# A change to a kernel

A Trainium2 kernel in raw Bass. Each change is traced through the code before it is run; then its result is given, and at the end why.

## The inputs

From the reference program:

~~~python
D_MODEL = 1024
BATCH = 1
SEQ = 1024
DEPTH = 1
D_MIX = D_MODEL
N_BRANCH = 3
LRU_HEADS = 4
LRU_BLOCK = D_MIX // LRU_HEADS
LRU_CONV_WIDTH = 4
LRU_C = 8.0
HGRN_HEADS = 8
HGRN_DK = D_MIX // HGRN_HEADS
HGRN_DV = D_MIX // HGRN_HEADS
HGRN_CHUNK = 64
GATE_CLIP = 30.0
CONF_WIDTH = 31
MEM_LEN = 256
XA_HEADS = 4
XA_HEAD_DIM = D_MODEL // XA_HEADS
D_FF = 4 * D_MODEL
EPS = 1e-6
IN_SPLIT_SIZES = (D_MIX, D_MIX,
                  D_MIX, D_MIX, D_MIX, D_MIX,
                  D_MIX, D_MIX,
                  N_BRANCH * D_MODEL)
N_IN = sum(IN_SPLIT_SIZES)
kernel_name = "hybrid_rglru_hgrn2_conformer_block"
~~~

The reference program's inputs, by name, type and shape:

~~~text
x: float32 [1, 1024, 1024]
mem: float32 [1, 256, 1024]
hgrn_lower_bounds: float32 [1, 1024]
norm_pre_mix: float32 [1, 1024]
norm_post_mix: float32 [1, 1024]
w_in: float32 [1, 1024, 11264]
lru_conv_w: float32 [1, 4, 1024]
lru_conv_b: float32 [1, 1024]
lru_wx: float32 [1, 4, 256, 256]
lru_bx: float32 [1, 1024]
lru_wa: float32 [1, 4, 256, 256]
lru_ba: float32 [1, 1024]
lru_lambda: float32 [1, 1024]
hgrn_norm_g: float32 [1, 128]
conf_dw_w: float32 [1, 31, 1024]
conf_dw_b: float32 [1, 1024]
conf_ln_g: float32 [1, 1024]
conf_ln_b: float32 [1, 1024]
w_branch: float32 [1, 3, 1024, 1024]
w_mix_out: float32 [1, 1024, 1024]
norm_pre_xa: float32 [1, 1024]
norm_post_xa: float32 [1, 1024]
mem_norm_g: float32 [1, 1024]
xa_wq: float32 [1, 1024, 1024]
xa_wkv: float32 [1, 1024, 2048]
xa_wo: float32 [1, 1024, 1024]
norm_pre_mlp: float32 [1, 1024]
norm_post_mlp: float32 [1, 1024]
mlp_w1: float32 [1, 1024, 4096]
mlp_w2: float32 [1, 4096, 1024]
~~~

## The kernel

This version passes the check below. Parts that the changes do not touch are left out, as marked.

~~~python
from contextlib import ExitStack
import concourse.bass as bass
from concourse import mybir
F32 = mybir.dt.float32
F32R = mybir.dt.float32r
U8 = mybir.dt.uint8
ACT = mybir.ActivationFunctionType
ALU = mybir.AluOpType
AX_X = mybir.AxisListType.X
P = 128
D = 1024
T = 1024
M = 256
KB = D // P
HALF = T // 2
CHUNK = 128
NCH = T // CHUNK
LEVELS = 7
# ... lines 19 to 28 left out
(G_PRE_MIX, G_POST_MIX, G_PRE_XA, G_POST_XA, G_PRE_MLP, G_POST_MLP, G_MEM, HLB, LRU_B, LRU_BX,
 LRU_BA, LRU_LAM, HG_G, CONF_B, CONF_G, CONF_LB) = range(16)
# ... lines 31 to 59 left out
    def at(self, ins):
        ins.then_inc(self.sem, 1)
        self.k += 1
        return self.base + self.k
# ... lines 64 to 66 left out
        self.per, self.start, self.before = per, start, self.base + self.k
# ... lines 68 to 78 left out
def build(nc, xT, memT, wall, lru_gates, params, masks, ident_in, out):
    with ExitStack() as ctx:
        def sem(name):
            return ctx.enter_context(nc.semaphore(name))
# ... lines 83 to 85 left out
        def at(name, offset, shape, dt=F32):
            return nc.alloc_sbuf_tensor_at(name, shape, dt, offset=origin + offset)
        ROW = T * 4
        HROW = HALF * 4
        ident = at("ident", 0, [P, P])
        ones = at("ones", 512, [P, P])
        lvmask = at("lvmask", 1024, [P, LEVELS, CHUNK // 2], U8)
        par = at("par", 1472, [P, KB, NP])
        der = at("der", 1472 + 4 * KB * NP, [P, 16, KB])
        small = at("small", 1472 + 4 * KB * NP + 512, [P, 16])
        WGT = 1472 + 4 * KB * NP + 512 + 64
        w_raw = at("w_raw", WGT, [P, 2, KB, P])
        w_hi = at("w_hi", WGT + 2 * ROW, [P, 2, KB, P], F32R)
        w_lo = at("w_lo", WGT + 4 * ROW, [P, 2, KB, P], F32R)
        w_kv = at("w_kv", WGT + 2 * ROW, [P, 4, KB, P])
        KV_SLOT = (0, 2, 1, 3)
        M0 = N_CONF // 2
        HT = WGT + 6 * ROW
        h_hi = at("h_hi", HT, [P, KB, T], F32R)
        h_lo = at("h_lo", HT + KB * ROW, [P, KB, T], F32R)
        xsq = at("xsq", HT + 14 * ROW, [P, 2, T])
        CONV = HT + 16 * ROW
        PAD = CW - 1
        UB = (T + PAD + 2) * 4
        ub = [at(f"ub{p}", CONV + p * UB, [P, T + PAD]) for p in range(2)]
        sigb = at("sigb", CONV + 2 * UB, [P, T])
        cout = at("cout", CONV + 2 * UB + 3 * ROW, [P, T])
        gbuf = at("gbuf", CONV + 2 * UB + 4 * ROW, [P, T])
        cmu = at("cmu", CONV + 2 * UB + 5 * ROW, [P, T])
        crs = at("crs", CONV + 2 * UB + 6 * ROW, [P, T])
        ARENA = CONV + 2 * UB + 7 * ROW
        kv_sb = [at(f"kv{i}", CONV + 2 * i * ROW, s, F32R) for i, s in
                 enumerate(([P, KB, M], [P, KB, M], [P, MT, D], [P, MT, D]))]
        macc = [at(f"macc{h}", CONV + h * 4 * ROW, [P, KB, HALF]) for h in range(2)]
        gst = [at(f"gst{i}", ARENA + (18 + i) * ROW, [P, 2, HALF]) for i in range(2)]
        cdev = at("cdev", HT + 8 * ROW, [P, KB, T])
        assert 5 * ROW <= 2 * UB + 3 * ROW
        xx = [at(f"xx{h}", CONV + h * 4 * ROW, [P, KB, HALF]) for h in range(2)]
        sqm = at("sqm", ARENA - ROW, [P, 2, HALF])
        mask_f = at("mask_f", ARENA + 19 * ROW, [P, LEVELS, CHUNK // 2])
        x_sb = at("x_sb", ARENA, [P, KB, T])
        mem = at("mem", ARENA + 8 * ROW, [P, KB, M])
        mem_g = at("mem_g", ARENA + 10 * ROW, [P, KB, M])
        k_t = at("k_t", ARENA + 12 * ROW, [P, 2, M])
        m_rt = at("m_rt", ARENA + 12 * ROW + 2 * M * 4, [P, MT])
        m_id = at("m_id", ARENA + 13 * ROW, [P, MT, P])
        mem_sq = at("mem_sq", ARENA + 14 * ROW, [P, KB, M])
        x_acc = at("x_acc", ARENA + 16 * ROW, [P, T])
        x_r = at("x_r", ARENA + 17 * ROW, [P, T])
        m_acc = at("m_acc", ARENA + 18 * ROW, [P, M])
        m_r = at("m_r", ARENA + 18 * ROW + 1024, [P, M])
        ht = at("ht", ARENA + 14 * ROW, [P, 2, T])
        LXB = (T + 2 * LW) * 4
        lxb = [at(f"lxb{p}", ARENA + p * LXB, [P, T + LW - 1]) for p in range(2)]
        L = ARENA + 2 * LXB
        lxc = at("lxc", L, [P, 2, T])
        lxc_hi = at("lxc_hi", L + 2 * ROW, [P, 2, T], F32R)
        lxc_lo = at("lxc_lo", L + 4 * ROW, [P, 2, T], F32R)
        ltanh = at("ltanh", L + 2 * ROW, [P, 2, T])
        ldec = at("ldec", L + 4 * ROW, [P, 2, T])
        lg_raw = at("lg_raw", L + 6 * ROW, [P, 2, 2, 2 * P])
        lg_hi = at("lg_hi", L + 7 * ROW, [P, 2, 2, 2 * P], F32R)
        lg_lo = at("lg_lo", L + 8 * ROW, [P, 2, 2, 2 * P], F32R)
        lgx = at("lgx", L + 9 * ROW, [P, 2, T])
        lga = at("lga", L + 11 * ROW, [P, 2, T])
        lsq = at("lsq", L + 13 * ROW, [P, 2, T])
        lgel = at("lgel", L + 15 * ROW, [P, 2, T])
        TOP = L + 17 * ROW
        assert origin + TOP <= nc.sbuf_usable_end, (origin + TOP, nc.sbuf_usable_end)
        names = ("zc", "sp", "sn", "f", "b", "k", "q", "qp2", "kp0", "kp1", "vt", "vtok", "gg", "attn",
                 "kr", "krt", "qpf", "state", "osq")
# ... lines 157 to 163 stand in the diff
        hg["oc"] = at("hg_oc", CONV + 2 * UB + ROW, [P, T])
        hg["rt"] = at("hg_rt", CONV + 2 * UB + 2 * ROW, [P, T])
        yb_hi = [at(f"yb_hi{s}", ARENA + s * 8 * ROW, [P, KB, HALF], F32R) for s in range(2)]
        yb_lo = [at(f"yb_lo{s}", ARENA + s * 8 * ROW + 4 * ROW, [P, KB, HALF], F32R) for s in range(2)]
        yst = [at(f"yst{i}", ARENA + (16 + i) * ROW, [P, 2, HALF]) for i in range(2)]
        xs = at("xs", ARENA + 16 * ROW, [P, 2, HALF])
        nt = at("nt", ARENA + 17 * ROW, [P, 2, HALF])
        nacc = [at(f"nacc{h}", ARENA + 18 * ROW + h * HROW, [P, HALF]) for h in range(2)]
        rn = [at(f"rn{h}", ARENA + 19 * ROW + h * HROW, [P, HALF]) for h in range(2)]
        assert origin + ARENA + 20 * ROW <= nc.sbuf_usable_end, (origin + ARENA + 20 * ROW, nc.sbuf_usable_end)
        hx_hi = [at(f"hx_hi{h}", HT + h * 8 * ROW, [P, KB, HALF], F32R) for h in range(2)]
        hx_lo = [at(f"hx_lo{h}", HT + h * 8 * ROW + 4 * ROW, [P, KB, HALF], F32R) for h in range(2)]
        kh, kl = (at(f"k_{s}", HT + 2 * i * ROW, [P, KB, M], F32R) for i, s in enumerate(("hi", "lo")))
        vh, vl = (at(f"v_{s}", HT + (4 + 2 * i) * ROW, [P, MT, D], F32R) for i, s in enumerate(("hi", "lo")))
        prob = [at(f"prob{i}", HT + (8 + i) * ROW, [P, ST, M]) for i in range(2)]
        pt_hi = at("pt_hi", HT + 10 * ROW, [P, MT, HALF], F32R)
        pt_lo = at("pt_lo", HT + 11 * ROW, [P, MT, HALF], F32R)
        ps = [ctx.enter_context(nc.psum_tensor(f"ps{u}", [P, T], F32)) for u in range(2)]
        xa = ctx.enter_context(nc.psum_tensor("xa", [P, T], F32))
        xb = ctx.enter_context(nc.psum_tensor("xb", [P, T], F32))
        cacc = [xa, xb]
        def key_bank(n):
            return ps[n % 2][:, n // 2 % 2 * HALF:n // 2 % 2 * HALF + M]
        spare = [ps[u][:, HALF:] for u in range(2)]
        stat = [xa[:, h * HALF:(h + 1) * HALF] for h in range(2)]
        def half_bank(u, r):
            return ps[u][:, r * HALF:(r + 1) * HALF]
        def dram(name, shape, dt=F32):
            return nc.dram_tensor(name, shape, dt, kind="Internal").ap()
        kv_d = [dram(f"kv_d{i}", [P, 2 * T]) for i in range(4)]
        glu_d = dram("glu_d", [KB // 2, P, T])
        conv_d = dram("conv_d", [KB, P, T])
        lru_d = dram("lru_d", [KB, P, T])
        hgrn_d = dram("hgrn_d", [KB, P, T])
        gate_d = dram("gate_d", [3 * KB, P, T])
        x_d = dram("x_d", [D, T])
        branch_d = (lru_d, hgrn_d, conv_d)
        def half_pair(d, t, h):
            return d[bass.ds(t, 2), :, h * HALF:(h + 1) * HALF].rearrange("t p n -> p t n")
        def rows_pair(d, j, h):
            return d[2 * j * P:(2 * j + 2) * P, h * HALF:(h + 1) * HALF].rearrange("(t p) n -> p t n", p=P)
        def pc(c, j):
            return par[:, bass.ds(c, 1), j]
        eps = small[:, 15:16]
        def one(d, t):
            return d[bass.ds(t, 1)].rearrange("t p n -> p (t n)")
        par_in, ident_loaded, mask_in, mem_in = sem("par_in"), sem("ident_loaded"), sem("mask_in"), sems("mem_in")
        x_in = sems("x_in")
        w_loaded = sems("w_loaded")
        kvw_loaded = sems("kvw_loaded", 4)
        k_scaled = sem("k_scaled")
        w_split = sem("w_split")
        w_high = sem("w_high")
        mm_done = sem("mm_done")
        evac = sems("evac")
        dve_step, act_step = sem("dve_step"), sem("act_step")
        exps_ready = sem("exps_ready")
        consts_ready = sem("consts_ready")
        mem_sq_done, mem_acc_done, mem_stat, mem_rt = sem("mem_sq_done"), sem("mem_acc_done"), sem("mem_stat"), sem("mem_rt")
        mem_scaled, mem_normed = sem("mem_scaled"), sem("mem_normed")
        kv_hi_done, kv_stored = sem("kv_hi_done"), sem("kv_stored")
        xsq_done, xacc_done, x_stat, x_rt = sem("xsq_done"), sem("xacc_done"), sem("x_stat"), sem("x_rt")
        h_normed, h_hi_done, h_split = sem("h_normed"), sem("h_hi_done"), sem("h_split")
        conv_done, conv_stored, glu_stored, glu_loaded = sem("conv_done"), sem("conv_stored"), sem("glu_stored"), sems("glu_loaded")
        lg_loaded, lg_split, xc_ready, xc_hi_done, lru_split = (sem(s) for s in ("lg_loaded", "lg_split", "xc_ready", "xc_hi_done", "lru_split"))
        lmm_done, lgate_done, la_ready, ldec_done, lm_ready, lmult_done, ylru_ready = (
            sem(s) for s in ("lmm_done", "lgate_done", "la_ready", "ldec_done", "lm_ready", "lmult_done", "ylru_ready"))
        ylru_stored = sem("ylru_stored")
        hsig, hsigq, hsigg, diag_done, lv_ready, lv_done, lv_free = (
            sem(s) for s in ("hsig", "hsigq", "hsigg", "diag_done", "lv_ready", "lv_done", "lv_free"))
        vtr_done, vtok_done, kr_ready, ktr_done, krt_done, ds_done, state_ready = (
            sem(s) for s in ("vtr_done", "vtok_done", "kr_ready", "ktr_done", "krt_done", "ds_done", "state_ready"))
        out_done, osq_done, oc_done, hstat_done, hrt_done, hy_ready, hy_stored, hy_free = (
            sem(s) for s in ("out_done", "osq_done", "oc_done", "hstat_done", "hrt_done", "hy_ready", "hy_stored", "hy_free"))
# ... lines 238 to 257 left out
        def _(pe):
# ... lines 259 to 269 left out
            def half_of(u, n):
                cols = slice(n * HALF, (n + 1) * HALF)
                return product(u, ps[u][:, cols], h_hi, h_lo, cols)
# ... lines 273 to 283 left out
                    for r in range(2):
                        half_pair(2 * i + r, r, hi, lo)
            def keys_tile(n):
                slot = KV_SLOT[n % 4]
                pe.wait_ge(kvw_loaded[slot], 16 * (n // 4 + 1))
                if n >= 4:
                    pe.wait_ge(evac[n % 2], n // 2 - 1)
                for k in range(KB):
                    if n == 0 and k % 4 == 0:
                        pe.wait_ge(mem_scaled, k // 4 + 1)
                    mm = nc.tensor.matmul(key_bank(n), w_kv[:, slot, k], mem_g[:, k], start=k == 0, stop=k == KB - 1)
                mm.then_inc(mm_done, 1)
            def values_tile(n):
                slot, group, pair = KV_SLOT[n % 4], (n - KB) // 4, n % 4
                pe.wait_ge(kvw_loaded[slot], 16 * (n // 4 + 1))
                for mt in range(MT):
                    if n == KB:
                        pe.wait_ge(evac[mt], KB // 2)
                    for k in range(2):
                        mm = nc.tensor.matmul(ps[mt][:, group * HALF:(group + 1) * HALF],
                                              mem_g[:, 2 * pair + k, mt * P:(mt + 1) * P],
                                              w_kv[:, slot, 4 * k:4 * k + 4].rearrange("p a n -> p (a n)"),
                                              start=pair == 0 and k == 0, stop=pair == 3 and k == 1)
                mm.then_inc(mm_done, 1)
            keys_tile(0)
            pe.wait_ge(mem_acc_done, 1)
            nc.tensor.matmul(xa[:, 0:M], ones[:], m_acc[:], start=True, stop=True).then_inc(mem_stat, 1)
            for n in range(1, KB):
                keys_tile(n)
            pe.wait_ge(xacc_done, KB)
            for n in range(2):
                cols = slice(n * HALF, (n + 1) * HALF)
                mm = nc.tensor.matmul(xb[:, cols], ones[:], x_acc[:, cols], start=True, stop=True)
            mm.then_inc(x_stat, 1)
            for n in range(KB, 2 * KB):
                values_tile(n)
            pe.wait_ge(h_split, KB)
            with pe.Fori(N_CONF // 2, N_LRU // 2) as m:
                full_tile(m, 0)
                full_tile(m, 1)
            with pe.Fori(0, KB // 2) as b:
                m = N_LRU // 2 + 2 * b
                for q in range(3):
                    full_tile(m + q // 2, q % 2)
                take(m + 1, 1)
                half_of(1, 0)
                pe.wait_ge(lg_split, b + 1)
                pe.wait_ge(lru_split, 2 * b + 2)
                for p in range(2):
                    for g, acc in enumerate((xa, xb)):
                        if p:
                            pe.wait_ge(lgate_done, 4 * b + g + 1)
                        for n in range(2):
                            cols = slice(n * HALF, (n + 1) * HALF)
                            for k in range(2):
                                w = slice(p * P, (p + 1) * P)
                                mm = mm3(acc[:, cols], lg_hi[:, g, k, w], lg_lo[:, g, k, w],
                                         lxc_hi[:, k, cols], lxc_lo[:, k, cols], k == 0, k == 1)
                        mm.then_inc(lmm_done, 1)
                half_of(1, 1).then_inc(mm_done, 1)
            def per_chunk(n, product):
                for c in range(n):
                    mm = product(c, slice(c * CHUNK, (c + 1) * CHUNK))
                return mm
            def level(h, l):
                pe.wait_ge(lv_ready, LEVELS * h + l)
                pe.wait_ge(lv_free, (LEVELS + 1) * h + max(l - 1, 1))
                keys = hg["k"] if l == 1 else hg[f"kp{l % 2}"]
                for c in range(NCH):
# ... lines 353 to 359 stand in the diff
                pe.wait_ge(vtok_done, h)
                per_chunk(NCH - 1, lambda c, ch: nc.tensor.transpose(xa[:, ch], hg["kr"][:, ch], ident[:])).then_inc(ktr_done, 1)
            def chunk_states(h):
                pe.wait_ge(krt_done, h)
                per_chunk(NCH - 1, lambda c, ch: nc.tensor.matmul(
                    xa[:, ch], hg["krt"][:, ch], hg["vtok"][:, ch], start=True, stop=True)).then_inc(ds_done, 1)
            def head_output(h):
                pe.wait_ge(lv_free, (LEVELS + 1) * h)
                pe.wait_ge(state_ready, h)
                def product(c, ch):
                    mm = nc.tensor.matmul(xb[:, ch], hg["vtok"][:, ch], hg["attn"][:, ch], start=True, stop=c == 0)
                    if c:
                        before = slice((c - 1) * CHUNK, c * CHUNK)
                        mm = nc.tensor.matmul(xb[:, ch], hg["state"][:, before], hg["qpf"][:, ch], start=False, stop=True)
                    return mm
                per_chunk(NCH, product).then_inc(out_done, 1)
            def head_stat(h):
                pe.wait_ge(osq_done, h)
                for n in range(2):
                    cols = slice(n * HALF, (n + 1) * HALF)
                    mm = nc.tensor.matmul(xa[:, cols], ones[:], hg["osq"][:, cols], start=True, stop=True)
                mm.then_inc(hstat_done, 1)
            def tiles_beside_tail(m, h):
                take(m, 0)
                half_of(0, 0)
                level(h - 1, LEVELS)
                keys_turn(h)
                half_of(0, 1).then_inc(mm_done, 1)
                chunk_states(h)
                take(m, 1)
                half_of(1, 0)
                head_output(h)
                half_of(1, 1).then_inc(mm_done, 1)
                head_stat(h)
            for h in runs(pe, KB):
                m = N_HG // 2 + 2 * h
                if first(h):
                    full_tile(m, 0)
                    full_tile(m, 1)
                else:
                    tiles_beside_tail(m, h)
                take(m + 1, 0)
                half_of(0, 0)
                pe.wait_ge(evac[1], m + 1)
                if not first(h):
                    pe.wait_ge(oc_done, h)
                per_chunk(NCH, lambda c, ch: nc.tensor.matmul(
                    xb[:, ch], hg["k"][:, ch], hg["q"][:, ch], start=True, stop=True)).then_inc(diag_done, 1)
# ... lines 408 to 416 stand in the diff
                level(h, 6)
                pe.wait_ge(evac[0], m + 2)
                if not first(h):
                    pe.wait_ge(hy_ready, h)
                per_chunk(NCH, lambda c, ch: nc.tensor.transpose(xa[:, ch], hg["vt"][:, ch], ident[:])).then_inc(vtr_done, 1)
            tiles_beside_tail(N_GATE // 2, KB)
            with pe.Fori(N_GATE // 2 + 1, N_BR // 2) as m:
                full_tile(m, 0)
                full_tile(m, 1)
            def all_tokens_sum(acc, ready, count, done):
                pe.wait_ge(ready, count)
                for n in range(2):
                    cols = slice(n * HALF, (n + 1) * HALF)
                    mm = nc.tensor.matmul(xa[:, cols], ones[:], acc[:, cols], start=True, stop=True)
                mm.then_inc(done, 1)
            for i in range(6):
                pe.wait_ge(y_split, 4 * (i + 1))
                if i > 1:
                    half_tiles((N_BR + KB * i) // 2, yb_hi[i % 2], yb_lo[i % 2])
                    continue
                for j in range(4):
                    half_pair(N_BR // 2 + 4 * i + j, j % 2, yb_hi[i], yb_lo[i])
                    if i == 0 and j == 0:
                        all_tokens_sum(cmu, csum_ready, KB, cmean_mm)
                    if i == 1 and j == 2:
                        all_tokens_sum(crs, cvar_ready, KB, cvar_mm)
            def norm_stat(h, q):
                pe.wait_ge(nacc_ready[h], q)
                nc.tensor.matmul(stat[h], ones[:], nacc[h][:], start=True, stop=True).then_inc(nstat_done[h], 1)
            def with_norm(n0, hi, lo, h=None, q=None):
                m = n0 // 2
                if h is None:
                    half_tiles(m, hi, lo)
                    return
                half_pair(m, 0, hi, lo)
                norm_stat(h, q)
                half_pair(m + 1, 1, hi, lo)
                half_pair(m + 2, 0, hi, lo)
                norm_stat(h, q + 1)
                half_pair(m + 3, 1, hi, lo)
            pe.wait_ge(mg_split, 8)
            with_norm(N_MIX, hx_hi[0], hx_lo[0])
            pe.wait_ge(mg_split, 16)
            with_norm(N_MIX + KB, hx_hi[1], hx_lo[1], 0, 1)
            pe.wait_ge(hx_split, 4)
            with_norm(N_Q, hx_hi[0], hx_lo[0], 1, 1)
            pe.wait_ge(hx_split, 8)
            with_norm(N_Q + KB, hx_hi[1], hx_lo[1])
            def scores(h, hd):
                for st in range(ST):
                    c = (h * XA_HEADS + hd) * ST + st
                    if c >= 2:
                        pe.wait_ge(exp_done, c - 1)
                    bank = xb[:, (c % 2) * HALF:(c % 2) * HALF + M]
                    rows = slice(st * P, (st + 1) * P)
                    for k in range(2):
                        t = 2 * hd + k
                        mm = mm3(bank, yb_hi[h][:, t, rows], yb_lo[h][:, t, rows], kh[:, t], kl[:, t], k == 0, k == 1)
                    mm.then_inc(sc_done, 1)
            def probs_turn(h, hd):
                i = h * XA_HEADS + hd
                pe.wait_ge(p_ready, ST * (i + 1))
                for mt in range(MT):
                    for st in range(ST):
                        at0 = mt * HALF + st * P
                        mm = nc.tensor.transpose(xa[:, at0:at0 + P], prob[i % 2][:, st, mt * P:(mt + 1) * P], ident[:])
                mm.then_inc(tr_done, 1)
            def values(h, hd):
                i = h * XA_HEADS + hd
# ... lines 486 to 533 left out
        def _(dve):
# ... lines 535 to 540 left out
            def scaled(out, x, gain, r):
                return v.scalar_tensor_tensor(out, x, gain, r, ALU.mult, ALU.mult)
            def newton(y, t, total, scale):
                done(v.scalar_tensor_tensor(t, total, EPS / scale, t, ALU.add, ALU.mult))
                return v.scalar_tensor_tensor(y, t, 1.5, y, ALU.subtract, ALU.mult)
            def add(out, a, b):
                return v.tensor_tensor(out, a, b, ALU.add)
            def mul(out, a, b):
                return v.tensor_tensor(out, a, b, ALU.mult)
            def sub(out, a, b):
                return v.tensor_tensor(out, a, b, ALU.subtract)
            def affine(out, x, a, b):
                return v.tensor_scalar(out, x, a, b, ALU.mult, ALU.add)
# ... lines 554 to 557 left out
            def negated(gain):
                return v.tensor_scalar(der[:, NEG + NEG_GAINS.index(gain)], par[:, :, gain], -1.0, None, ALU.mult)
            dve.wait_ge(par_in, 16)
            done(negated(G_MEM))
            for i in range(2):
                dve.wait_ge(mem_in[i], 16)
                rows = slice(4 * i, 4 * i + 4)
                v.tensor_tensor(mem_g[:, rows], mem[:, rows],
                                der[:, NEG + NEG_GAINS.index(G_MEM), rows].rearrange("p (k o) -> p k o", o=1).to_broadcast([P, 4, M]),
                                ALU.mult).then_inc(mem_scaled, 1)
# ... lines 568 to 571 left out
            def token_scales():
                dve.wait_ge(ident_loaded, 16)
                for mt in range(MT):
                    done(mul(m_id[:, mt], m_r[:, mt * P:(mt + 1) * P], ident[:]))
# ... lines 576 to 578 left out
            def derived():
# ... lines 580 to 585 left out
                done(mul(TM, TE, TR))
# ... lines 587 to 590 left out
                done(mul(TZ, TW, TZ))
                done(mul(TZ2, TZ, TZ))
                done(v.tensor_scalar(TP, TZ2, 1.0 / 15.0, None, ALU.mult))
                for c in (13, 11, 9, 7, 5, 3):
                    done(v.scalar_tensor_tensor(TP, TP, 1.0 / c, TZ2, ALU.add, ALU.mult))
                done(v.scalar_tensor_tensor(TP, TP, 1.0, TZ, ALU.add, ALU.mult))
                done(v.tensor_scalar(TM, par[:, :, LRU_LAM], -1.0, 0.0, ALU.mult, ALU.max))
                done(v.scalar_tensor_tensor(TM, TP, 2.0, TM, ALU.mult, ALU.add))
                done(v.tensor_scalar(CA, TM, -LRU_C, None, ALU.mult))
            def keys_scaled(n):
# ... lines 601 to 604 left out
                mul(k_t[:, n % 2], key_bank(n), m_r[:]).then_inc(k_scaled, 1)
# ... lines 606 to 624 left out
            def values_low(group, mt):
# ... lines 626 to 628 left out
                v.scalar_tensor_tensor(kv_sb[3][:, mt, cols], ps[mt][:, cols], m_rt[:, mt:mt + 1],
                                       kv_sb[2][:, mt, cols].bitcast(F32), ALU.mult, ALU.subtract).then_inc(evac[mt], 2)
# ... lines 631 to 647 left out
            def conv_taps(src, c, taps, base):
                for j in taps:
                    w = pc(c, CONF_W + j)
                    acc = cacc[j % 2][:]
                    if j == CW - 1:
                        s.wait(base + j - 1)
                        ins = v.scalar_tensor_tensor(cout[:], src[:, j:j + T], w, acc, ALU.mult, ALU.add)
                    elif j >= 2:
                        s.wait(base + j - 1)
                        ins = v.scalar_tensor_tensor(acc, src[:, j:j + T], w, acc, ALU.mult, ALU.add)
                    elif j == 0:
                        ins = affine(acc, src[:, 0:T], w, pc(c, CONF_B))
                    else:
                        ins = v.tensor_scalar(acc, src[:, j:j + T], w, None, ALU.mult)
# ... lines 662 to 671 left out
                    dve.wait_ge(csum_ready, q)
                add(cmu[:], cmu[:], cout[:]).then_inc(csum_ready, 1)
            dve.wait_ge(kv_stored, 64)
            for p in range(2):
                v.memset(ub[p][:, 0:PAD], 0.0)
            done(v.memset(cmu[:], 0.0))
            s.loop(CW)
            for i in runs(dve, KB // 2):
                s.body(i)
                m = N_CONF // 2 + 2 * i
                dve.wait_ge(evac[1], m + 1)
                mul(ub[0][:, PAD:], ps[0][:], sigb[:]).then_inc(evac[0], 1)
                dve.wait_ge(evac[0], m + 1)
                base = s.base
                conv_taps(ub[0], 2 * i, range(16), base)
                dve.wait_ge(evac[1], m + 2)
                if not first(i):
                    dve.wait_ge(glu_stored, 16 * i)
                mul(ub[1][:, PAD:], ps[0][:], sigb[:]).then_inc(evac[0], 1)
                cout_free(i, not first(i))
                last = conv_taps(ub[0], 2 * i, range(16, CW), base)
                conv_end(i, not first(i), last)
            s.end(KB // 2)
            for p in range(2):
                done(v.memset(lxb[p][:, 0:LW - 1], 0.0))
            s.loop(13)
            with dve.Fori(0, KB // 2) as b:
                s.body(b)
                m = N_LRU // 2 + 2 * b
                dve.wait_ge(lg_loaded, 16 * b + 16)
                done(v.tensor_copy(lg_hi[:], lg_raw[:]))
                low(lg_lo[:], lg_raw[:], lg_hi[:]).then_inc(lg_split, 1)
                for p in range(2):
                    c = 2 * b + p
                    dve.wait_ge(evac[p], m + 1)
                    done(affine(lxc[:, p], lxb[p][:, 0:T], pc(c, LRU_W), pc(c, LRU_B)))
                    for j in range(1, LW):
                        ins = v.scalar_tensor_tensor(lxc[:, p], lxb[p][:, j:j + T], pc(c, LRU_W + j), lxc[:, p], ALU.mult, ALU.add)
                        if j < LW - 1:
                            done(ins)
                    ins.then_inc(xc_ready, 1)
                for p in range(2):
                    dve.wait_ge(xc_hi_done, 2 * b + p + 1)
                    low(lxc_lo[:, p], lxc[:, p], lxc_hi[:, p]).then_inc(lru_split, 1)
                gated = []
                for p in range(2):
                    dve.wait_ge(lgate_done, 4 * b + 2 * p + 2)
                    ca = der[:, 2, bass.ds(2 * b + p, 1)]
                    v.tensor_scalar(lga[:, p], lga[:, p], ca, -1e-6, ALU.mult, ALU.min).then_inc(la_ready, 1)
                    gated.append(s.at(mul(lgx[:, p], lgx[:, p], lxc[:, p])))
                for p in range(2):
                    dve.wait_ge(ldec_done, 2 * b + p + 1)
                    v.scalar_tensor_tensor(ltanh[:, p], lsq[:, p], 1.0, ltanh[:, p], ALU.add, ALU.mult).then_inc(lm_ready, 1)
                for p in range(2):
                    dve.wait_ge(lmult_done, 2 * b + p + 1)
                    s.wait(gated[p])
                    done(mul(lgx[:, p], lgx[:, p], lsq[:, p]))
                    s.wait(s.at(v.tensor_tensor_scan(lga[:, p], ldec[:, p], lgx[:, p], 0.0, ALU.mult, ALU.add)))
                    dve.wait_ge(evac[p], m + 2)
                    mul(lgel[:, p], lga[:, p], lgel[:, p]).then_inc(ylru_ready, 1)
            s.end(KB // 2)
            def sides(t, c):
                both = t[:].rearrange("p (n two c) -> p n two c", two=2, c=c)
                return both[:, :, 0], both[:, :, 1]
            def all_blocks(x, c):
                return x.to_broadcast([P, HALF // c, c])
            zc, sp_, sn, f, b, k, q, gg = (hg[x] for x in ("zc", "sp", "sn", "f", "b", "k", "q", "gg"))
            def queries(h, l, last):
                c = 2 ** (l - 1)
# ... lines 741 to 747 stand in the diff
                fl, fr = sides(f, c)
                dve.wait_ge(lv_ready, LEVELS * h + l)
                if l == 1:
                    done(v.tensor_copy(bl, fr))
                else:
                    done(mul(bl, bl, all_blocks(fr[:, :, c - 1:c], c)))
                return s.at(mul(fr, fr, all_blocks(fl[:, :, c - 1:c], c)))
            def scores_out(h, l):
                c = 2 ** (l - 1)
                dve.wait_ge(lv_done, LEVELS * h + l)
                v.memset(small[:, 14:15], 0.0)
                chunks = hg["attn"][:].rearrange("p (ch n two c) -> p ch n two c", ch=NCH, two=2, c=c)
                mask = lvmask[:, l - 1].rearrange("p (o n c) -> p o n c", o=1, c=c).to_broadcast([P, NCH, CHUNK // 2 // c, c])
                bank = xb[:, (l % 2) * HALF:(l % 2 + 1) * HALF].rearrange("p (ch n c) -> p ch n c", ch=NCH, c=c)
                v.copy_predicated(chunks[:, :, :, 1], mask, bank).then_inc(lv_free, 1)
            def states(h):
                dve.wait_ge(ylru_stored, 16 * KB // 2)
                dve.wait_ge(ds_done, h)
                done(v.tensor_copy(hg["state"][:, 0:CHUNK], xa[:, 0:CHUNK]))
                for c in range(1, NCH - 1):
                    ch = slice(c * CHUNK, (c + 1) * CHUNK)
                    ins = v.scalar_tensor_tensor(hg["state"][:, ch], hg["state"][:, (c - 1) * CHUNK:c * CHUNK],
                                                 f[:, (c + 1) * CHUNK - 1:(c + 1) * CHUNK], xa[:, ch], ALU.mult, ALU.add)
                    if c < NCH - 2:
                        done(ins)
                ins.then_inc(state_ready, 1)
            def gated_output(h, m):
                dve.wait_ge(evac[1], m)
                dve.wait_ge(oc_done, h)
                return s.at(v.scalar_tensor_tensor(gg[:], gg[:], -1.0, hg["oc"][:], ALU.mult, ALU.mult))
            def normed_output(h, gated):
                dve.wait_ge(hrt_done, h)
                done(newton(hg["rt"][:], hg["nw"][:], xa[:], 1.0 / P))
                s.wait(gated)
                mul(gg[:], gg[:], hg["rt"][:]).then_inc(hy_ready, 1)
            def head(h):
                m = N_HG // 2 + 2 * h
                if not first(h):
                    scores_out(h - 1, LEVELS)
                dve.wait_ge(mm_done, 2 * m + 1)
                v.tensor_scalar(zc[:], ps[0][:], CLIP, -CLIP, ALU.min, ALU.max).then_inc(evac[0], 1)
                if first(h):
                    for t in ("b", "kp0", "kp1"):
                        last = s.at(v.memset(hg[t][:], 1.0))
                    s.wait(last)
                else:
                    states(h)
                    dve.wait_ge(state_ready, h)
                lb, lb1 = (der[:, i, bass.ds(h, 1)] for i in (0, 1))
                dve.wait_ge(hsig, 2 * h + 2)
                done(v.scalar_tensor_tensor(f[:], sn[:], lb, sp_[:], ALU.mult, ALU.add))
                s.at(v.tensor_scalar(f[:], f[:], 1.0, None, ALU.min))
                s.at(v.tensor_scalar(k[:], sn[:], lb1, 0.0, ALU.mult, ALU.max))
                last = s.at(v.memset(sides(b, 1)[1], 1.0))
                if not first(h):
                    gated = gated_output(h, m)
                dve.wait_ge(hsigq, h + 1)
                v.scalar_tensor_tensor(q[:], ps[1][:], DK_SCALE, hg["qs"][:], ALU.mult, ALU.mult).then_inc(evac[1], 1)
                dve.wait_ge(evac[1], m + 1)
                queries(h, 1, last)
                last = widen(h, 1)
                queries(h, 2, last)
                if not first(h):
                    normed_output(h, gated)
                dve.wait_ge(diag_done, h + 1)
# ... lines 813 to 829 stand in the diff
            s.loop(28, start=1)
            with dve.Fori(1, KB) as h:
                s.body(h)
                head(h)
            s.end(KB)
            scores_out(KB - 1, LEVELS)
            states(KB)
            normed_output(KB, gated_output(KB, N_GATE // 2))
            def centred(p):
                idx, j = divmod(p, 4)
                h = BR_ORDER[idx][1]
                cols = slice(h * HALF, (h + 1) * HALF)
                dve.wait_ge(cdev_ready, KB)
                dve.wait_ge(y_split, p - 1)
                for u in range(2):
                    mul(yst[p % 2][:, u], cdev[:, 2 * j + u, cols], crs[:, cols]).then_inc(y_pre, 1)
            def split_branch(p):
                idx, j = divmod(p, 4)
                dve.wait_ge(y_hi_done, p + 1)
                low(yb_lo[idx % 2][:, 2 * j:2 * j + 2], yst[p % 2][:], yb_hi[idx % 2][:, 2 * j:2 * j + 2]).then_inc(y_split, 1)
            v.memset(ub[0][:, 0:PAD], 0.0)
            done(v.memset(crs[:], 0.0))
            for i in range(KB // 2):
                dve.wait_ge(glu_loaded[i % 2], 16 * (i // 2) + 16)
                cout_free(i + KB // 2, True)
                last = conv_taps(ub[1 - i % 2], 2 * i + 1, range(CW), s.base + s.k)
                conv_end(i + KB // 2, True, last)
                if i:
                    split_branch(i - 1)
            split_branch(KB // 2 - 1)
            def mixed_low(q):
                h, j = BR_ORDER[q // 4][1], q % 4
                for u in range(2):
                    t = 2 * j + u
                    dve.wait_ge(mg_hi_done, KB * h + t + 1)
                    low(hx_lo[h][:, t], macc[h][:, t], hx_hi[h][:, t]).then_inc(mg_split, 1)
            def deviations(j):
                dve.wait_ge(cdev_loaded[j], 16)
                for u in range(2):
                    t = 2 * j + u
                    sub(cdev[:, t], cmu[:], cdev[:, t]).then_inc(cdev_ready, 1)
            def variance(j):
                for u, buf in enumerate((cout, gbuf)):
                    dve.wait_ge(cdev_sq, 2 * j + u + 1)
                    if j or u:
                        dve.wait_ge(cvar_ready, 2 * j + u)
                    add(crs[:], crs[:], buf[:]).then_inc(cvar_ready, 1)
            for q in range(24):
                idx, j = divmod(q, 4)
                br, h = BR_ORDER[idx]
                m = N_BR // 2 + q
                slot = gst[q % 2]
                if q < 20:
                    if BR_ORDER[idx + 1][0] == 2:
                        centred(q + 4)
                    split_branch(q + 4)
                dve.wait_ge(g_loaded[q % 2], 16 * (q // 2) + 16)
                for u in range(2):
                    dve.wait_ge(mm_done, 2 * m + u + 1)
                    out_ = slot[:, u] if br else macc[h][:, 2 * j + u]
                    mul(out_, half_bank(u, q % 2), slot[:, u]).then_inc(evac[u], 1)
                if br:
                    if br == 2:
                        dve.wait_ge(g_used, sums_to(4 * BR_ORDER.index((1, h)) + j))
                    for u in range(2):
                        dve.wait_ge(evac[u], m + 1)
                        t = 2 * j + u
                        add(macc[h][:, t], macc[h][:, t], slot[:, u]).then_inc(g_used, 1)
                if 0 < q < 5:
# ... lines 899 to 995 left out
            def softmax_stat(i, st):
# ... lines 997 to 1000 left out
                v.tensor_scalar(small[:, 4 + c % 4:5 + c % 4], small[:, c % 4:c % 4 + 1], -XA_SCALE, None, ALU.mult).then_inc(nmax_ready, 1)
            def softmax_div(i, st):
# ... lines 1003 to 1006 left out
                v.tensor_scalar(prob[i % 2][:, st], prob[i % 2][:, st], total, None, ALU.mult).then_inc(p_ready, 1)
# ... lines 1008 to 1029 left out
            def up_out(m, h, b, j, r):
                for u in range(2):
                    n = KB * (FFB * h + b) + 2 * j + u
                    dve.wait_ge(relu_done, n + 1)
                    mul(sqm[:, u], sqm[:, u], half_bank(u, r)).then_inc(evac[u], 1)
# ... lines 1035 to 1079 left out
        def _(act):
# ... lines 1081 to 1104 left out
            def values_high(group):
                act.wait_ge(mem_normed, 1)
                act.wait_ge(mm_done, KB + 4 * (group + 1))
                for mt in range(MT):
                    cols = slice(group * HALF, (group + 1) * HALF)
                    a.activation(kv_sb[2][:, mt, cols], ps[mt][:, cols], ACT.Identity, scale=m_rt[:, mt:mt + 1]).then_inc(kv_hi_done, 1)
# ... lines 1111 to 1123 left out
            with act.Fori(0, KB) as c:
# ... lines 1125 to 1127 left out
                a.activation(sigb[:], ps[1][:], ACT.Sigmoid).then_inc(evac[1], 1)
            def gelu(m, p):
                act.wait_ge(mm_done, 2 * m + p + 3)
                a.activation(lgel[:, p], ps[p][:], ACT.Gelu_apprx_tanh).then_inc(evac[p], 1)
            s.loop(2)
            for b in runs(act, KB // 2):
                s.body(b)
                m = N_LRU // 2 + 2 * b
                for p in range(2):
                    act.wait_ge(mm_done, 2 * m + p + 1)
                    copy(lxb[p][:, LW - 1:], ps[p][:]).then_inc(evac[p], 1)
# ... lines 1139 to 1143 left out
                if not first(b):
                    act.wait_ge(ylru_stored, 16 * b)
                gelu(m, 0)
                for p in range(2):
                    for g, (out_, acc, bias) in enumerate(((lgx, xa, LRU_BX), (lga, xb, LRU_BA))):
                        act.wait_ge(lmm_done, 4 * b + 2 * p + g + 1)
                        a.activation(out_[:, p], acc[:], ACT.Sigmoid, bias=pc(2 * b + p, bias)).then_inc(lgate_done, 1)
# ... lines 1151 to 1164 left out
            def output(h):
                act.wait_ge(ylru_stored, 16 * KB // 2)
# ... lines 1167 to 1172 left out
            def head(h):
# ... lines 1174 to 1182 left out
                a.activation(hg["qs"][:], ps[1][:], ACT.Sigmoid).then_inc(hsigq, 1)
# ... lines 1184 to 1186 left out
                copy(hg["vt"][:], ps[0][:]).then_inc(evac[0], 1)
                act.wait_ge(lv_ready, LEVELS * h + 1)
                act.wait_ge(mm_done, 2 * m + 4)
                a.activation(hg["sp"][:], ps[1][:], ACT.Sigmoid).then_inc(hsigg, 1)
# ... lines 1191 to 1201 left out
            def branch_high(p):
                idx, j = divmod(p, 4)
                y = yst[p % 2]
                if BR_ORDER[idx][0] == 2:
                    for u in range(2):
                        act.wait_ge(y_pre, KB * BR_ORDER[idx][1] + 2 * j + u + 1)
                        c = 2 * j + u
                        last = s.at(a.activation(y[:, u], y[:, u], ACT.Silu, bias=pc(c, CONF_LB), scale=pc(c, CONF_G)))
# ... lines 1210 to 1213 left out
            for i in range(4):
                for r in range(3):
                    for u, buf in enumerate((sigb, gbuf)):
# ... lines 1217 to 1220 left out
                        a.activation(buf[:], ps[u][:], ACT.Sigmoid).then_inc(evac[u], 1)
# ... lines 1222 to 1389 left out
        def _(pool):
            nc.gpsimd.memset(small[:, 12:13], 0.0).then_inc(w_high, 1)
            pool.wait_ge(w_high, 1)
            for i in runs(pool, (N_END - N_CONF) // 2):
                m = M0 + i
                for u in range(2):
# ... lines 1396 to 1398 left out
                    nc.gpsimd.tensor_scalar(w_hi[:, u], w_raw[:, u], 1.0, 1.0, ALU.mult, ALU.mult).then_inc(w_high, 1)
# ... lines 1400 to 1402 left out
        def _(sp):
# ... lines 1404 to 1449 left out
            def lru_store(b):
                sp.wait_ge(ylru_ready, 2 * b)
                sp.dma_start(lru_d[bass.ds(2 * b - 2, 2)].rearrange("t p n -> p t n"), lgel[:]).then_inc(ylru_stored, 16)
# ... lines 1453 to 1463 left out
            def hgrn_store(h):
                sp.wait_ge(hy_ready, h)
                sp.dma_start(one(hgrn_d, h - 1), hg["gg"][:]).then_inc(hy_stored, 16)
                sp.wait_ge(hy_stored, 16 * h)
            sp.sem_inc(hy_free, 1)
            for h in runs(sp, KB):
# ... lines 1470 to 1474 left out
                else:
                    hgrn_store(h)
                    sp.sem_inc(hy_free, 1)
# ... lines 1478 to 1552 left out
def kernel(x, mem, hgrn_lower_bounds, norm_pre_mix, norm_post_mix, w_in, lru_conv_w, lru_conv_b, lru_wx, lru_bx,
# ... lines 1554 to 1590 left out
    params[:, :, HG_G] = np.asarray(hgrn_norm_g)[0][:, None]
# ... lines 1592 to 1594 left out
    masks = np.stack([(j // (2 * c) == r // c) & (j % (2 * c) < c) for c in (2 ** l for l in range(LEVELS))], 1).astype(f32)
# ... lines 1596 to 1605 left out
~~~

## The check

Each version is built for the chip and then run in the instruction-level simulator with its race detector on. The run must end, and the outputs must be finite and agree with the reference within bounds. A version can fail by a data race, a semaphore race, a deadlock, NaN or inf, wrong values, a read of memory that it has not written, or a refusal by the build. The simulator fills memory that was never written with NaN and refuses most reads of bytes that still belong to an earlier tile. The race detector takes semaphore waits and drains, with what follows from them, as order. Queue order serves between TensorE's matmuls and transposes, except in the row-tile case below; on another engine it does not order a compute instruction's write after an earlier compute instruction's read, whatever the distance. It also counts as data races, when nothing orders them, two engines on one PSUM bank and 32-partition quadrant, reads included; two matmuls from different row tiles of one tiling mode into one bank and quadrant; and two Pool instructions in which different Q7 cores both read or both write the same 16 partitions, the cores being counted from each operand's start partition. A wait on an engine's compute instruction covers its earlier compute instructions. Most reads of SBUF or PSUM bytes last written under another tensor's name are refused, padding included.

## Change 1, to the kernel above

~~~diff
--- before.py
+++ after.py
@@ -157,7 +157,7 @@
         hg = {}
         for i, name in enumerate(names):
             hg[name] = at(f"hg_{name}", ARENA + i * ROW, [P, T])
-        hqp = [at(f"hg_qp{i}", ARENA + 7 * ROW + i * HROW, [P, HALF]) for i in range(2)]
+        hqp = [at(f"hg_qp{i}", ARENA + (7, 19)[i // 2] * ROW + i % 2 * HROW, [P, HALF]) for i in range(4)]
         hg["qs"] = at("hg_qs", CONV, [P, T])
         hg["nw"] = at("hg_nw", CONV + 2 * UB + 6 * ROW, [P, T])
         assert ROW <= UB
@@ -353,7 +353,7 @@
                     w = CHUNK // 2
                     at0 = (l % 2) * HALF + c * w
                     mm = nc.tensor.matmul(xb[:, at0:at0 + w], keys[:, c * CHUNK:(c + 1) * CHUNK],
-                                          hqp[l % 2][:, c * w:(c + 1) * w], start=True, stop=True)
+                                          hqp[l % 4][:, c * w:(c + 1) * w], start=True, stop=True)
                 mm.then_inc(lv_done, 1)
             def keys_turn(h):
                 pe.wait_ge(kr_ready, h)
@@ -408,9 +408,9 @@
                 half_of(0, 1).then_inc(mm_done, 1)
                 level(h, 1)
                 level(h, 2)
-                level(h, 3)
                 take(m + 1, 1)
                 half_of(1, 0)
+                level(h, 3)
                 level(h, 4)
                 half_of(1, 1).then_inc(mm_done, 1)
                 level(h, 5)
@@ -741,7 +741,7 @@
                 s.wait(last)
                 if l > 1:
                     mul(sides(hg[f"kp{l % 2}"], c)[0], sides(k, c)[0], sides(b, c)[0])
-                mul(hqp[l % 2][:].rearrange("p (n c) -> p n c", c=c), sides(q, c)[1], sides(f, c)[1]).then_inc(lv_ready, 1)
+                mul(hqp[l % 4][:].rearrange("p (n c) -> p n c", c=c), sides(q, c)[1], sides(f, c)[1]).then_inc(lv_ready, 1)
             def widen(h, l):
                 c = 2 ** (l - 1)
                 bl, _ = sides(b, c)
@@ -813,17 +813,18 @@
                 v.tensor_tensor(hg["attn"][:].rearrange("p (n c) -> p n c", c=CHUNK), xb[:].rearrange("p (n c) -> p n c", c=CHUNK),
                                 ident[:].rearrange("p (o c) -> p o c", o=1).to_broadcast([P, NCH, CHUNK]), ALU.mult).then_inc(lv_free, 1)
                 dve.wait_ge(lv_free, (LEVELS + 1) * h + 1)
-                scores_out(h, 1)
                 for l in range(2, LEVELS):
                     last = widen(h, l)
+                    if l > 2:
+                        dve.wait_ge(lv_done, LEVELS * h + l - 1)
                     queries(h, l + 1, last)
-                    if l == 5:
-                        dve.wait_ge(hsigg, h + 1)
-                        dve.wait_ge(hy_free, h + 1)
-                        v.scalar_tensor_tensor(gg[:], ps[1][:], pc(h, HG_G), sp_[:], ALU.mult, ALU.mult).then_inc(evac[1], 1)
-                    scores_out(h, l)
+                    scores_out(h, l - 1)
+                dve.wait_ge(hsigg, h + 1)
+                dve.wait_ge(hy_free, h + 1)
+                v.scalar_tensor_tensor(gg[:], ps[1][:], pc(h, HG_G), sp_[:], ALU.mult, ALU.mult).then_inc(evac[1], 1)
                 s.wait(widen(h, LEVELS))
                 mul(hg["kr"][:], k[:], b[:]).then_inc(kr_ready, 1)
+                scores_out(h, LEVELS - 1)
                 s.at(mul(hg["qpf"][:], q[:], f[:]))
             dve.wait_ge(ylru_ready, KB)
             head(0)
~~~

### Trace

1. The hunks, in order.
 - Hunk 1: `hqp` grows from two half-row buffers to four. Buffers 0 and 1 stay at `ARENA + 7*ROW`; 2 and 3 go to `ARENA + 19*ROW` and 2048 bytes past it.
 - Hunk 2: PE `level` reads `hqp[l % 4]`.
 - Hunk 3: PE `level(h, 3)` moves behind `take(m + 1, 1)` and `half_of(1, 0)`.
 - Hunk 4: `queries` writes `hqp[l % 4]`.
 - Hunk 5: in DVE `head`, `scores_out` lags one level, a wait on `lv_done` is added for l > 2, the `gg` product moves after the loop, and `scores_out(h, 6)` follows `kr`.

2. Semaphore counts. The diagonal gives `lv_free` 8h+1, and `scores_out(l)` gives 8h+1+l. PE `level(h, l)` waits for 8h+max(l-1,1), so level 3 needs 8h+2, from `scores_out(1)`. That comes in trip l=2 after `queries(3)`, and needs only `lv_done` 7h+1 from level 1. Level 4 needs 8h+3 from `scores_out(2)`, in trip l=3; level 2 precedes it on PE. Trip l=6 waits for `lv_done` 7h+5. Level 5 needs `lv_ready` 7h+5 (trip 4) and `lv_free` 8h+4 (`scores_out(3)`, trip 4). Level 6 needs 8h+5, given in trip 5. Level 7 needs 8h+6, given in trip 6. No cycle appears here.

3. Can the moved `gg` product stall? It needs `hsigg`, given by ACT after `mm_done` 2m+4. PE posts that at `half_of(1, 1)` after level 4, whose needs are met in trip 3. The head's last PE item waits `evac[0]` at m+2, from ACT's `vt` copy. Tile m+2 on `ps[1]` waits for `evac[1]` through `take`, and DVE reaches `gg` without that tile. `hy_free` starts with a free increment by SP. No deadlock is seen.

4. Does moving level 3 break `take(m + 1, 1)`? The `ps[1]` bank is freed by the `q` product, which DVE issues before `queries(h, 1)`. It does not depend on level 3. The move closes.

5. Reuse of `kp` and `hqp`. Trip l writes `kp{(l+1)%2}`, last read by level l-1; the added wait `dve.wait_ge(lv_done, LEVELS * h + l - 1)` covers it for l > 2. For l=2 the target is `kp1`, last read by level 7 of the previous head, and `scores_out(h - 1, LEVELS)` waited for that. With four slots, level 5 rewrites slot 1, read by level 1; level 6 slot 2, read by 2; level 7 slot 3, read by 3. The added waits are past all of these. Across heads the wait for level 7 covers everything.

6. PSUM banks. `scores_out(l)` reads half l%2 of `xb`, one bank. PE then may run level l+1, in the other half. Level l+2 in the same half waits for `scores_out(l)`. At the tail, `scores_out(6)` reads half 0 beside level 7 in half 1. These are different banks, as the PSUM page requires.

7. The `s` counts. `scores_out` and `queries` add no `s.at`, and the number of `widen` calls is the same, so 28 stands. For the writes to `attn`: inside the loop the `s.wait(last)` in `queries` comes between two `scores_out`. Between `scores_out(h, 6)` and the next head's `scores_out(h, 7)` only `s.at(qpf)` and `s.body` stand. Formerly `s.wait(widen(h, LEVELS))` came between. Level 7 waits only for 8h+6, not the 8h+7 that `scores_out(6)` gives. Whether `s.body` waits is in left-out lines, so this pair stays open.

8. Who else owns `ARENA + 19*ROW`? `names` has 19 entries, so `osq`, index 18, ends at 19*ROW, and the row looks free in the HGRN set. The assert on `ARENA + 20 * ROW` already holds, so space closes. The other names are `mask_f` (early load), `gst[1]`, `rn` (later phases), and the LRU set, which needs bytes.

9. LRU bytes relative to ARENA. `LXB = (T + 2 * LW) * 4` with LW = 4 (the reference's convolution width) is (1024+8)*4 = 4128. L is 8256 = 2*ROW + 64. `lgel` starts at L + 15*ROW = 17*ROW + 64 and spans two rows, ending at 19*ROW + 64. So `lgel[:, 1]` occupies 18*ROW+64 to 19*ROW+64, and its last 64 bytes, tokens 1008 to 1023, are the first 64 bytes of `hqp[2]`. Any positive LW gives an overlap.

10. Who reads those bytes late? The last LRU store, `sp.dma_start(lru_d[bass.ds(2 * b - 2, 2)]..., lgel[:]).then_inc(ylru_stored, 16)` with b = 4, reads `lgel` after `ylru_ready` reaches 8. Its end is `ylru_stored` = 64.

11. Who writes them first? In head 0, `queries(h, 2, last)` writes `hqp[2]` columns 0 to 511. Is it ordered after `ylru_stored` 64? DVE before head 0 has `dve.wait_ge(ylru_ready, KB)`, which is DVE's own mark that the data are ready, not that the DMA has read them. Then DVE waits for `mm_done`, `hsig`, `hsigq` and `evac`. `states`, which waits for `ylru_stored` 64, is skipped in the first head by `if first(h)`. ACT's printed LRU wait is `16 * b`, at most 48 at b = 3; the wait for 64 stands in `output(h)`, which serves a finished head. The printed lines guard exactly the two rows `lgel` used to share, `state` (17) and `osq` (18). Parts of ACT `head` and SP's loop are left out, yet a guard there would make the ones in `states` and `output` superfluous.

12. Can weight loads order it by proxy? Tile products need later weight DMAs, possibly issued on SP behind the store. The DMA page says completion is not FIFO per issuing engine, so another DMA's semaphore does not cover the store. SP's `sem_inc(hy_free, 1)` is awaited by DVE only at `gg`, after the write.

13. Weighing. The level protocol, slots and banks close. The fault is the write to `hqp[2]` in head 0 over the last 64 bytes per partition of `lgel`, which the final LRU store reads with nothing printed ordering them. A race detector flags it whatever the timing; the values may well come out right. The open `attn` pair is of the same class. The forecast is a data race; the remaining doubt is an unseen wait for the store.

Verdict before the run: it fails with a data race (chance of passing: 10 in 100).

### Result

The version failed with a data race.

~~~text
RaceCondition: Single-core race (core 0)
WRITE(hg_qp2_129) without proper synchronization with prior op READ(lgel_107) that updates ylru_stored to 64, but this WRITE only waited on ylru_stored >= 48. The prior op is SDMA packets on HWDGE queue of SP (qSPDynamicHW) engines 0,1,2,3,4,5,6,7,8,9,10,11,12,13,14,15 (#78 on engine 0).
Prior Instruction I-11791 :  SP DMACopy wait:S[ylru_ready]>=8 out=[dt.float32@lru_d_set+786432:[[1024, 128], [131072, 2], [1, 1024]]] in=[dt.float32@lgel_107_set:[[2048, 128], [1024, 2], [1, 1024]]] queue=qSPDynamicHW mode=Copy oob_is_err=True cce_op=AluOpType.bypass single_packet=False ant_dge_precooked=True  update:S[ylru_stored]+=16
Current Instruction I-7177 : DVE TensorTensor out=[dt.float32@hg_qp2_129_set:[[512, 128], [1, 512]]] in=[dt.float32@hg_q_114_set+2:[[1024, 128], [4, 256], [1, 2]], dt.float32@hg_f_111_set+2:[[1024, 128], [4, 256], [1, 2]]] op=AluOpType.mult  update:S[lv_ready]++1
~~~

## Trying a fix

Steps 9 to 11 found this: I-7177 writes `hg_qp2` over bytes that I-11791 reads from `lgel`, bringing `ylru_stored` to 64; only 48 is awaited. Slots 2 and 3 need other bytes: `sigb` idles here. Step 7's open `attn` pair gets a wait too.

~~~diff
--- before.py
+++ after.py
@@ -158,5 +158,5 @@
         for i, name in enumerate(names):
             hg[name] = at(f"hg_{name}", ARENA + i * ROW, [P, T])
-        hqp = [at(f"hg_qp{i}", ARENA + (7, 19)[i // 2] * ROW + i % 2 * HROW, [P, HALF]) for i in range(4)]
+        hqp = [at(f"hg_qp{i}", (ARENA + 7 * ROW, CONV + 2 * UB)[i // 2] + i % 2 * HROW, [P, HALF]) for i in range(4)]
         hg["qs"] = at("hg_qs", CONV, [P, T])
         hg["nw"] = at("hg_nw", CONV + 2 * UB + 6 * ROW, [P, T])
@@ -827,4 +827,5 @@
                 scores_out(h, LEVELS - 1)
                 s.at(mul(hg["qpf"][:], q[:], f[:]))
+                dve.wait_ge(lv_free, (LEVELS + 1) * h + LEVELS)
             dve.wait_ge(ylru_ready, KB)
             head(0)
~~~

The row of `sigb` is last read by DVE in the convolution, with later step waits in between, and next written by ACT after `mm_done` of the gate tile, which PE posts behind level 7. No store reads it between these. The new wait counts 8h + 1 + 6, which DVE itself has posted. The risk is a left-out use of `sigb` during HGRN, or a fault further on; neither seems likely. Chance of passing: 82 in 100.

The patched version passed the check.

The pass confirms that slots 2 and 3 in the row of `sigb` cure the race; all four slots stay. That the row idles during HGRN partly rested on left-out lines. The `lv_free` wait was not tested alone and may be more order than needed. A DVE wait for `ylru_stored` 64 before `queries(h, 2, last)` was another place to mend. The patched version was not run on a chip.

## Why change 1 failed

By the DMA page, a DMA's full completion count says that it is done with its bytes; `ylru_ready` marks the data as ready, not as read. Before the change no HGRN tensor lay on the tail of `lgel`, and `state` and `osq`, on the rest, had waits. On a chip nothing else printed orders the pair either. Whether the store is slow enough to read overwritten bytes is not run.

The trace in hindsight. The forecast was right. Steps 9, 10 and 11 decided it, and they hold. The message confirms the pair and the counts; the size of the overlap comes from the offsets in the code.

Steps 11 and 12 leaned on left-out parts of the ACT and SP code; the message settles that no hidden wait for the last store reached that write. Step 12 drew too much from the DMA page. Within one ring a later packet's write comes after an earlier packet's read, so the full count of a later DMA that uses every ring of the store would cover the store's read of `lgel`. Whether a weight load stood so behind the store is in left-out lines; the message shows that nothing of the kind ordered this write.

Step 7 left open the two writes of `attn` by `scores_out(h, 6)` and `scores_out(h, 7)`. The message does not name that pair. The patched version adds a wait for `lv_free` 8h+7, the count that `scores_out(h, 6)` gives, so it does not have that doubt. Whether the failing version had a race there stays open, since `s.body` is not printed.

To carry over. When a buffer moves to a row that looks free in its own phase, add up in bytes where the previous phase's tensors end, padding included. Then either place it clear of them or check that the first write is ordered after every earlier use of those bytes, for a DMA's read most simply by a wait for its full completion count. Check the first trip above all, where a guarded helper may be skipped.
